# A change to a kernel

A Trainium2 kernel in Tile for eight cores. Each change is traced through the code before it is run; then its result is given, and at the end why.

## The inputs

From the reference program:

~~~python
D_MODEL = 1024
BATCH = 1
SEQ = 512
DEPTH = 1
ATTN_HEADS = 8
ATTN_HEAD_DIM = D_MODEL // 16
ATTN_WIDTH = ATTN_HEADS * ATTN_HEAD_DIM
RET_HEADS = 4
RET_HEAD_DIM = D_MODEL // 8
RET_WIDTH = RET_HEADS * RET_HEAD_DIM
MIX_WIDTH = ATTN_WIDTH + RET_WIDTH
N_IN_SLICES = 7
MOBA_BLOCK = 256
MOBA_TOPK = 3
Q_BLOCK = 128
RET_CHUNK = 256
REL_BUCKETS = 32
REL_MAX_DIST = 128
ROPE_BASE = 10000.0
N_GROUPS = 4
EXPERTS_PER_GROUP = 8
N_EXPERTS = N_GROUPS * EXPERTS_PER_GROUP
D_EXPERT = D_MODEL // 2
TOP_K_INNER = 2
ALPHA = (2.0 * DEPTH) ** 0.25
BETA = (8.0 * DEPTH) ** -0.25
LN_EPS = 1e-5
kernel_name = "hymba_moba_retnet_hmoe_deepnorm"
_drawn_inputs = setup_float32
def setup_float32(seed: int = 0) -> dict:
    key = jax.random.key(0)
    ks = jax.random.split(key, 16)
    f32 = jnp.float32
    x = jax.random.normal(ks[0], (BATCH, SEQ, D_MODEL), f32)
    w_in = jax.random.normal(ks[1], (DEPTH, D_MODEL, N_IN_SLICES * ATTN_WIDTH), f32) * D_MODEL ** -0.5
    col = jnp.arange(N_IN_SLICES * ATTN_WIDTH) // ATTN_WIDTH
    v_cols = (col == 2) | (col == 5)
    w_in = w_in * jnp.where(v_cols, BETA, 1.0).astype(f32)
    attn_out_gain = 1.0 + 0.02 * jax.random.normal(ks[2], (DEPTH, ATTN_WIDTH), f32)
    rel_bias_table = 0.5 * jax.random.normal(ks[3], (REL_BUCKETS, ATTN_HEADS), f32)
    w_out = jax.random.normal(ks[4], (DEPTH, MIX_WIDTH, D_MODEL), f32) * MIX_WIDTH ** -0.5 * BETA
    ln1_g = 1.0 + 0.02 * jax.random.normal(ks[5], (DEPTH, D_MODEL), f32)
    ln1_b = 0.02 * jax.random.normal(ks[6], (DEPTH, D_MODEL), f32)
    w_router_group = jax.random.normal(ks[7], (DEPTH, D_MODEL, N_GROUPS), f32) * D_MODEL ** -0.5
    b_router_group = 0.01 * jax.random.normal(ks[8], (DEPTH, N_GROUPS), f32)
    w_router_expert = jax.random.normal(ks[9], (DEPTH, D_MODEL, N_EXPERTS), f32) * D_MODEL ** -0.5
    b_router_expert = 0.01 * jax.random.normal(ks[10], (DEPTH, N_EXPERTS), f32)
    w_gate_up = jax.random.normal(ks[11], (DEPTH, N_EXPERTS, D_MODEL, 2 * D_EXPERT), f32) * D_MODEL ** -0.5 * BETA
    w_down = jax.random.normal(ks[12], (DEPTH, N_EXPERTS, D_EXPERT, D_MODEL), f32) * D_EXPERT ** -0.5 * BETA
    ln2_g = 1.0 + 0.02 * jax.random.normal(ks[13], (DEPTH, D_MODEL), f32)
    ln2_b = 0.02 * jax.random.normal(ks[14], (DEPTH, D_MODEL), f32)
    return {"x": x, "w_in": w_in, "attn_out_gain": attn_out_gain, "rel_bias_table": rel_bias_table,
            "w_out": w_out, "ln1_g": ln1_g, "ln1_b": ln1_b, "w_router_group": w_router_group,
            "b_router_group": b_router_group, "w_router_expert": w_router_expert,
            "b_router_expert": b_router_expert, "w_gate_up": w_gate_up, "w_down": w_down,
            "ln2_g": ln2_g, "ln2_b": ln2_b}
def setup_float32(seed=0):
    import zlib
    import numpy as np
    out = dict(_drawn_inputs(seed))
    spreads = {}
    factors = {'attn_out_gain': 23.628,
     'ln1_b': 2.678,
     'b_router_group': 63.271,
     'b_router_expert': 56.269,
     'ln2_g': 7.446,
     'ln2_b': 7.87}
    for name, (base, spread) in spreads.items():
        noise = np.random.default_rng([zlib.crc32(name.encode()), seed]).standard_normal(out[name].shape)
        drawn = base * np.exp(spread * noise) if base else spread * noise
        out[name] = __import__('jax').numpy.asarray(drawn.astype(out[name].dtype))
    for name, factor in factors.items():
        out[name] = (out[name] * factor).astype(out[name].dtype)
    return out
def setup_inputs():
    return {k: jnp.asarray(v).astype(jnp.bfloat16) for k, v in setup_float32(0).items()}
~~~

## The kernel

This version passes the check below. Lines that stand in the diff are not repeated here, as marked.

~~~python
import math
import numpy as np
import ml_dtypes
import concourse.bass as bass
from concourse import mybir
BF = mybir.dt.bfloat16
F32 = mybir.dt.float32
U32 = mybir.dt.uint32
I32 = mybir.dt.int32
ALU = mybir.AluOpType
ACT = mybir.ActivationFunctionType
AX = mybir.AxisListType
ET = mybir.EngineType
GROUPS = [list(range(8))]
ALPHA = 2.0 ** 0.25
# ... lines 16 to 26 stand in the diff
    c["ident"] = np.eye(128, dtype=np.float32).astype(bf)
    c["anti"] = np.eye(128, dtype=np.float32)[::-1].copy().astype(bf)
    half = 64
    inv = 10000.0 ** (-np.arange(half, dtype=np.float64) / half)
    ang = np.arange(512, dtype=np.float64)[None, :] * inv[:, None]
    cos = np.cos(ang)
    sin = np.sin(ang)
    rope = np.zeros((128, 2, 512), np.float64)
    rope[:64, 0] = cos
    rope[64:, 0] = cos
    rope[:64, 1] = sin
# ... lines 38 to 49 stand in the diff
    dist = 255 - np.arange(384)
    n = np.maximum(dist, 0)
    nf = np.maximum(n, 1).astype(np.float32)
    large = 16 + (np.log(nf / np.float32(16)) / np.float32(math.log(128 / 16)) * np.float32(16)).astype(np.int32)
    large = np.minimum(large, 31)
    bucket = np.where(n < 16, n, large)
    oh = np.zeros((32, 384), np.float32)
    oh[bucket, np.arange(384)] += 1.0
    oh[31] -= 1.0
    c["boh"] = oh.astype(bf)
    c["bmask"] = np.where(dist < 0, NEG, 0.0).astype(np.float32)[None, :]
    pair = np.zeros((128, 128), np.float32)
    for a in range(128):
        for b in range(128):
            if a % 64 == b % 64:
                pair[a, b] = 1.0
    c["pair"] = pair
    tri = np.zeros((128, 2, 128), np.float32)
    for a in range(128):
        for b in range(128):
            if a // 64 == b // 64:
                tri[a, 1, b] = 1.0
# ... lines 72 to 78 stand in the diff
    out = outs[0]
    V, S, T, G = nc.vector, nc.scalar, nc.tensor, nc.gpsimd
    cst = {k: nc.inline_tensor(v, name="c_" + k) for k, v in _consts().items()}
    pid = nc.partition_id()
    x = ins["x"][0]
    win = ins["w_in"][0].rearrange("(k p) (s c) -> p k s c", p=128, s=7)
    with tc.sbuf_pool(name="sb", bufs=1) as sb, tc.psum_pool(name="ps", bufs=8) as pp, \
            tc.sbuf_pool(name="wk", bufs=2) as wk:
        def bank(dt=F32):
            n = 512 if dt == F32 else 1024
            return pp.tile([128, n], dt, name="bank", tag="bank")
# ... lines 90 to 162 stand in the diff
        V.tensor_tensor(out=urow[:], in0=pv[0:1, 0:384], in1=bmask[:], op=ALU.add)
        udr = nc.dram_tensor("u_scratch", [1, 384], BF)
        G.dma_start(out=udr[:, :], in_=urow[:])
# ... lines 166 to 171 stand in the diff
            for k in range(8):
                T.transpose(pt[:, 128 * k:128 * k + 128], x4[:, i, 128 * k:128 * k + 128], ident[:])
            src = pt[:].rearrange("p (k t) -> p k t", k=8)
            if i % 2 == 0:
                V.tensor_copy(xT[:, :, 128 * i:128 * i + 128], src)
            else:
                S.copy(xT[:, :, 128 * i:128 * i + 128], src)
        pqk = bank()
        for k in range(8):
            T.matmul(pqk[:], lhsT=wqk[:, k].rearrange("p a b -> p (a b)"), rhs=xT[:, k], start=(k == 0), stop=(k == 7))
        qT = sb.tile([64, 512], BF, name="qT")
        kT = sb.tile([64, 512], BF, name="kT")
        S.mul(qT[:], pqk[0:64, :], 0.125)
        V.tensor_copy(kT[:], pqk[64:128, :])
        vv = sb.tile([128, 4, 128], BF, name="vv")
        snd = sb.tile([128, 4, 192], BF, name="snd")
        th = sb.tile([128, 4, 64], F32, name="th")
        for i in range(4):
            pvv = bank()
            for k in range(8):
                T.matmul(pvv[:, 0:192], lhsT=xT[:, k, 128 * i:128 * i + 128],
                         rhs=wv[:, k].rearrange("p a b -> p (a b)"), start=(k == 0), stop=(k == 7))
            V.tensor_copy(vv[:, i], pvv[:, 0:128])
            S.activation(th[:, i], pvv[:, 128:192], ACT.Tanh, scale=0.5)
            V.tensor_scalar(th[:, i], th[:, i], 0.5, 0.5, op0=ALU.mult, op1=ALU.add)
            V.tensor_tensor(out=snd[:, i, 128:192], in0=th[:, i], in1=pvv[:, 128:192], op=ALU.mult)
        rT = []
        for j in range(2):
# ... lines 200 to 209 stand in the diff
            V.tensor_tensor(out=b[64:128], in0=raw[0:64], in1=rope[0:64, 1], op=ALU.mult)
            V.tensor_tensor(out=r[:], in0=a[:], in1=b[:], op=ALU.add)
            rT.append(r)
        rqT, rkT = rT
        for i in range(4):
            n = 128 * (i + 1)
            ps = bank()
            T.matmul(ps[:, 0:n], lhsT=qT[:, 128 * i:128 * i + 128], rhs=kT[:, 0:n], start=True, stop=False)
            if i == 0:
                T.matmul(ps[:, 0:128], lhsT=anti[:], rhs=toe[:, 128:256], start=False, stop=True)
            else:
                T.matmul(ps[:, n - 256:n], lhsT=anti[:], rhs=toe[:], start=False, stop=True)
            nm = wk.tile([128, 1], F32, name="nm")
            V.tensor_reduce(out=nm[:], in_=ps[:, 0:n], axis=AX.X, op=ALU.max, negate=True)
            pe = wk.tile([128, 512], BF, name="pe")
            rs = wk.tile([128, 1], F32, name="rs")
            S.activation(pe[:, 0:n], ps[:, 0:n], ACT.Exp, bias=nm[:], scale=1.0, accum_out=rs[:])
            V.reciprocal(rs[:], rs[:])
            ptp = bank(BF)
            for j in range(i + 1):
                T.transpose(ptp[:, 128 * j:128 * j + 128], pe[:, 128 * j:128 * j + 128], ident[:])
            pts = wk.tile([128, 512], BF, name="pts")
            V.tensor_copy(pts[:, 0:n], ptp[:, 0:n])
            po = bank()
            for j in range(i + 1):
                T.matmul(po[:, 0:64], lhsT=pts[:, 128 * j:128 * j + 128], rhs=vv[:, j, 0:64], start=(j == 0), stop=(j == i))
            V.tensor_scalar(snd[:, i, 0:64], po[:, 0:64], rs[:], None, op0=ALU.mult)
        sT = []
        for j in range(4):
            n = 512 - 128 * j
            ps = bank()
            T.matmul(ps[:, 0:n], lhsT=rkT[:, 128 * j:128 * j + 128], rhs=rqT[:, 128 * j:512], start=True, stop=True)
            st = sb.tile([128, n], BF, name=f"sT{j}")
            V.scalar_tensor_tensor(out=st[:, 0:128], in0=ps[:, 0:128], scalar=dec[:, j:j + 1], in1=causal[:],
                                   op0=ALU.mult, op1=ALU.mult)
            if n > 128:
                S.activation(st[:, 128:n], ps[:, 128:n], ACT.Copy, scale=dec[:, j:j + 1])
            sT.append(st)
        for i in range(4):
            po = bank()
            for j in range(i + 1):
# ... lines 251 to 263 stand in the diff
        V.tensor_scalar(ssq[:], ssq[:], 1.0 / 512, EPS, op0=ALU.mult, op1=ALU.add)
        G.tensor_tensor(out=ssq[:], in0=ssq[:], in1=mhalf[0:64, 0:1], op=ALU.pow)
# ... lines 266 to 272 stand in the diff
            V.bn_aggr(mv[:, h], st6[:, h])
        rstd = sb.tile([64, 4], F32, name="rstd")
        V.tensor_scalar(rstd[:], mv[:, :, 1], EPS, None, op0=ALU.add)
        G.tensor_tensor(out=rstd[:], in0=rstd[:], in1=mhalf[0:64, :], op=ALU.pow)
        rn = sb.tile([64, 4, 128], F32, name="rn", tag="r_")
        for h in range(4):
            V.tensor_scalar(rn[:, h], retc[:, h], mv[:, h, 0:1], rstd[:, h:h + 1], op0=ALU.subtract, op1=ALU.mult)
        V.tensor_tensor(out=cat[:, 512:1024].rearrange("p (r f) -> p r f", r=8),
                        in0=rn[:].rearrange("p h (r f) -> p (h r) f", r=2), in1=rcv[:, :, 128:192], op=ALU.mult)
        pct = bank(BF)
        for k in range(8):
            T.transpose(pct[:, 64 * k:64 * k + 64], cat[:, 128 * k:128 * k + 128], ident[0:64, 0:64])
        catT = sb.tile([128, 8, 64], BF, name="catT")
        for k in range(4):
            V.tensor_tensor(out=catT[:, k], in0=pct[:, 64 * k:64 * k + 64],
                            in1=gain[:, k:k + 1].to_broadcast([128, 64]), op=ALU.mult)
        S.copy(catT[:, 4:8].rearrange("p k t -> p (k t)"), pct[:, 256:512])
        pm = bank()
        for k in range(8):
            for h in range(2):
                T.matmul(pm[64 * h:64 * h + 64, :], lhsT=catT[:, k], rhs=wo[:, k, 512 * h:512 * h + 512],
                         start=(k == 0), stop=(k == 7))
        def layer_norm(src, add, g, b, tag):
            r = sb.tile([128, 512], F32, name="r_" + tag, tag="r_")
            st = sb.tile([128, 2], F32, name="st_" + tag, tag="st_")
            V.scalar_tensor_tensor(out=r[:], in0=src[:], scalar=ALPHA, in1=add[:], op0=ALU.mult, op1=ALU.add,
                                   accum_out=st[:, 0:1])
            j2 = sb.tile([128, 512], F32, name="j_" + tag, tag="j_")
            S.activation(j2[:], r[:], ACT.Square, accum_out=st[:, 1:2])
            pst = bank()
            T.matmul(pst[:, 0:2], lhsT=pairm[:], rhs=st[:], start=True, stop=True)
            mm = sb.tile([128, 2], F32, name="mm_" + tag, tag="mm_")
            V.tensor_scalar(mm[:], pst[:, 0:2], 1.0 / 1024, None, op0=ALU.mult)
            var = sb.tile([128, 1], F32, name="var_" + tag, tag="var_")
            V.tensor_tensor(out=var[:], in0=mm[:, 0:1], in1=mm[:, 0:1], op=ALU.mult)
            V.scalar_tensor_tensor(out=var[:], in0=mm[:, 1:2], scalar=EPS, in1=var[:], op0=ALU.add, op1=ALU.subtract)
            G.tensor_tensor(out=var[:], in0=var[:], in1=mhalf[:, 0:1], op=ALU.pow)
            V.tensor_scalar(r[:], r[:], mm[:, 0:1], var[:], op0=ALU.subtract, op1=ALU.mult)
            V.tensor_tensor(out=r[:], in0=r[:], in1=g[:], op=ALU.mult)
            o = sb.tile([128, 512], BF, name="o_" + tag)
            V.tensor_tensor(out=o[:], in0=r[:], in1=b[:], op=ALU.add)
            return o
        hb = layer_norm(xown, pm, lnp["ln1_g"], lnp["ln1_b"], "ln1")
        pht = bank(BF)
        for c in range(4):
            T.transpose(pht[:, 128 * c:128 * c + 128], hb[:, 128 * c:128 * c + 128], ident[:])
        hT = sb.tile([128, 4, 128], BF, name="hT")
        V.tensor_copy(hT[:].rearrange("p c t -> p (c t)"), pht[:, 0:512])
        plg = bank()
        for o in range(2):
            for kk in range(8):
                h, c = kk // 4, kk % 4
                T.matmul(plg[64 * o:64 * o + 64, 0:36], lhsT=hT[:, c, 64 * h:64 * h + 64], rhs=wrt[:, kk],
                         start=(kk == 0), stop=(kk == 7))
        lg = sb.tile([128, 40], F32, name="lg")
# ... lines 328 to 335 stand in the diff
        V.max_index(gi8[:], g8[:], lg[:, 0:8])
        gif = sb.tile([128, 1], F32, name="gif")
        V.tensor_copy(gif[:], gi8[:, 0:1])
        ngm = sb.tile([128, 1], F32, name="ngm")
        V.tensor_scalar(ngm[:], g8[:, 0:1], -1.0, None, op0=ALU.mult)
        gex = sb.tile([128, 4], F32, name="gex")
        gsum = sb.tile([128, 1], F32, name="gsum")
        S.activation(gex[:], lg[:, 0:4], ACT.Exp, bias=ngm[:], scale=1.0, accum_out=gsum[:])
        pen = sb.tile([128, 4], F32, name="pen")
        V.tensor_scalar(pen[:], iota32[:, 0:4], gif[:], NEG, op0=ALU.not_equal, op1=ALU.mult)
        el = sb.tile([128, 4, 8], F32, name="el")
        V.tensor_tensor(out=el[:], in0=lg[:, 8:40].rearrange("p (g e) -> p g e", g=4),
                        in1=pen[:].unsqueeze(2).to_broadcast([128, 4, 8]), op=ALU.add)
        e8 = sb.tile([128, 8], F32, name="e8")
        ei8 = sb.tile([128, 8], U32, name="ei8")
        elf = el[:].rearrange("p g e -> p (g e)")
        V.max(e8[:], elf)
        V.max_index(ei8[:], e8[:], elf)
        eif = sb.tile([128, 2], F32, name="eif")
        V.tensor_copy(eif[:], ei8[:, 0:2])
        dd = sb.tile([128, 1], F32, name="dd")
        V.tensor_tensor(out=dd[:], in0=e8[:, 1:2], in1=e8[:, 0:1], op=ALU.subtract)
        ex = sb.tile([128, 1], F32, name="ex")
        S.activation(ex[:], dd[:], ACT.Exp)
        den = sb.tile([128, 1], F32, name="den")
        V.scalar_tensor_tensor(out=den[:], in0=ex[:], scalar=1.0, in1=gsum[:], op0=ALU.add, op1=ALU.mult)
        w1 = sb.tile([128, 1], F32, name="w1")
        V.reciprocal(w1[:], den[:])
        w2 = sb.tile([128, 1], F32, name="w2")
        V.tensor_tensor(out=w2[:], in0=w1[:], in1=ex[:], op=ALU.mult)
        W = sb.tile([128, 32], F32, name="W")
        W2 = sb.tile([128, 32], F32, name="W2")
        V.tensor_scalar(W[:], iota32[:], eif[:, 0:1], w1[:], op0=ALU.is_equal, op1=ALU.mult)
        V.tensor_scalar(W2[:], iota32[:], eif[:, 1:2], w2[:], op0=ALU.is_equal, op1=ALU.mult)
# ... lines 370 to 497 stand in the diff
~~~

## The check

Each version is built for the chip and then run in the instruction-level simulator with its race detector on. The run must end, and the outputs must be finite and agree with the reference within bounds. A version can fail by a data race, a semaphore race, a deadlock, NaN or inf, wrong values, a read of memory that it has not written, or a refusal by the build. The simulator fills memory that was never written with NaN and refuses most reads of bytes that still belong to an earlier tile. Tile gives a tile its slot at its first write; tiles of one tag take their slots in the order in which the code first writes them, while other ready work may be reordered; a deadlock over slots is found when the kernel is built.

## Change 1, to the kernel above

~~~diff
--- before.py
+++ after.py
@@ -16,11 +16,7 @@
 EPS = 1e-5
 NEG = -1.0e30
 def input_shard_spec():
-    eight = ("core_a", "core_b", "hbm")
-    return {
-        "w_gate_up": (None, eight, None, None),
-        "w_down": (None, eight, None, None),
-    }
+    return {}
 def _consts():
     bf = ml_dtypes.bfloat16
     c = {}
@@ -38,12 +34,13 @@
     rope[64:, 1] = -sin
     c["rope"] = rope.astype(np.float32).astype(bf)
     gam = 1.0 - np.exp(np.linspace(math.log(1.0 / 32), math.log(1.0 / 512), 4))
-    dec = np.zeros((8, 128, 8), np.float64)
+    dec = np.zeros((8, 128, 9), np.float64)
     t = np.arange(512).reshape(4, 128)
     for core in range(8):
         g = gam[core // 2]
         dec[core, :, 0:4] = (g ** (-(t - 256.0)) * (128.0 ** -0.5)).T
         dec[core, :, 4:8] = (g ** (t - 256.0)).T
+        dec[core, :, 8] = core
     c["decay"] = dec.astype(np.float32)
     kk = np.arange(128)
     c["causal"] = (kk[None, :] >= kk[:, None]).astype(np.float32).astype(bf)
@@ -72,7 +69,8 @@
                 if a < b:
                     tri[a, 0, b] = 1.0
     c["tri"] = tri.astype(bf)
-    c["iota"] = np.broadcast_to(np.arange(64, dtype=np.float32)[None, :], (128, 64)).copy()
+    c["iota"] = np.broadcast_to(np.arange(32, dtype=np.float32)[None, :], (128, 32)).copy()
+    c["iota1"] = np.broadcast_to(np.arange(1, 129, dtype=np.float32)[None, :], (128, 128)).astype(bf)
     return c
 def kernel(tc, ins, outs):
     nc = tc.nc
@@ -90,73 +88,27 @@
         def bcast(ap, n):
             return bass.AP(ap.tensor, ap.offset, [[0, n], [1, ap.shape[-1]]])
         ident = sb.tile([128, 128], BF, name="ident")
+        tabc = sb.tile([32, 1], BF, name="tabc")
+        def cload(name, shape, dt, eng=None):
+            t = sb.tile(shape, dt, name="k_" + name, tag="k_" + name)
+            (eng or S).dma_start(out=t[:], in_=cst[name][tuple(slice(None) for _ in shape)])
+            return t
+        x4 = sb.tile([128, 4, 1024], BF, name="x4", tag="bigA")
+        nc.sync.dma_start(out=tabc[:], in_=ins["rel_bias_table"][:, bass.ds(pid, 1)])
+        boh = cload("boh", [32, 384], BF)
+        bmask = cload("bmask", [1, 384], F32)
         S.dma_start(out=ident[:], in_=cst["ident"][:, :])
-        x4 = sb.tile([128, 4, 1024], BF, name="x4", tag="bigA")
         for i in range(4):
             S.dma_start(out=x4[:, i], in_=x[128 * i:128 * (i + 1), :])
-        wqk = sb.tile([128, 8, 2, 64], BF, name="wqk")
+        wqk = sb.tile([128, 8, 2, 64], BF, name="wqk", tag="wqk")
         wv = sb.tile([128, 8, 3, 64], BF, name="wv", tag="t4b")
         wr = sb.tile([128, 8, 2, 128], BF, name="wr", tag="t4a")
         for j, s in enumerate((0, 1)):
             nc.sync.dma_start(out=wqk[:, :, j], in_=win[:, :, s, bass.ds(pid * 64, 64)])
-        tabc = sb.tile([32, 1], BF, name="tabc")
-        nc.sync.dma_start(out=tabc[:], in_=ins["rel_bias_table"][:, bass.ds(pid, 1)])
         for j, s in enumerate((2, 5, 6)):
             nc.sync.dma_start(out=wv[:, :, j], in_=win[:, :, s, bass.ds(pid * 64, 64)])
         for j, s in enumerate((3, 4)):
             nc.sync.dma_start(out=wr[:, :, j], in_=win[:, :, s, bass.ds((pid // 2) * 128, 128)])
-        dec = sb.tile([128, 8], F32, name="dec")
-        nc.sync.dma_start(out=dec[:], in_=cst["decay"][bass.ds(pid, 1)].rearrange("o p f -> (o p) f"))
-        def cload(name, shape, dt):
-            t = sb.tile(shape, dt, name="k_" + name)
-            nc.sync.dma_start(out=t[:], in_=cst[name][tuple(slice(None) for _ in shape)])
-            return t
-        boh = cload("boh", [32, 384], BF)
-        bmask = cload("bmask", [1, 384], F32)
-        anti = cload("anti", [128, 128], BF)
-        rope = cload("rope", [128, 2, 512], BF)
-        causal = cload("causal", [128, 128], BF)
-        pairm = cload("pair", [128, 128], F32)
-        tri = cload("tri", [128, 2, 128], BF)
-        iota = cload("iota", [128, 64], F32)
-        wo = sb.tile([128, 8, 1024], BF, name="wo")
-        nc.sync.dma_start(out=wo[:], in_=ins["w_out"][0].rearrange("(k p) d -> p k d", p=128))
-        xo = x.rearrange("(i r a) (h f) -> r h a i f", i=4, r=8, h=2)
-        xown = sb.tile([128, 512], BF, name="xown")
-        for h in range(2):
-            nc.sync.dma_start(out=xown[64 * h:64 * h + 64],
-                              in_=xo[bass.ds(pid, 1), h].rearrange("r a i f -> (r a) i f"))
-        gain = sb.tile([128, 4], BF, name="gain")
-        nc.sync.dma_start(out=gain[:], in_=ins["attn_out_gain"][0].rearrange("(k p) -> p k", p=128))
-        lnp = {}
-        for nm in ("ln1_g", "ln1_b", "ln2_g", "ln2_b"):
-            t = sb.tile([128, 512], BF, name="p_" + nm)
-            for h in range(2):
-                nc.sync.dma_start(out=t[64 * h:64 * h + 64],
-                                  in_=bcast(ins[nm][0:1, 512 * h:512 * h + 512], 64))
-            lnp[nm] = t
-        wrt = sb.tile([128, 8, 36], BF, name="wrt")
-        nc.sync.dma_start(out=wrt[:, :, 0:4], in_=ins["w_router_group"][0].rearrange("(k p) e -> p k e", p=128))
-        nc.sync.dma_start(out=wrt[:, :, 4:36], in_=ins["w_router_expert"][0].rearrange("(k p) e -> p k e", p=128))
-        brt = sb.tile([128, 36], BF, name="brt")
-        nc.sync.dma_start(out=brt[:, 0:4], in_=bcast(ins["b_router_group"][0:1, :], 128))
-        nc.sync.dma_start(out=brt[:, 4:36], in_=bcast(ins["b_router_expert"][0:1, :], 128))
-        gu = [sb.tile([128, 8, 1024], BF, name=f"gu{e}") for e in range(4)]
-        dn = [sb.tile([128, 4, 1024], BF, name=f"dn{e}") for e in range(4)]
-        chain = []
-        def paced(o, i):
-            d = nc.sync.dma_start(out=o, in_=i)
-            if len(chain) >= 2:
-                tc.add_manual_dep(d.ins, chain[-2].ins.name,
-                                  mybir.DependencyInfo(mybir.DependencyClass.Sync, mybir.DependencyReason.DATA),
-                                  reason="pace")
-            chain.append(d)
-        for e in range(4):
-            wg = ins["w_gate_up"][0, e].rearrange("(k p) f -> p k f", p=128)
-            wd = ins["w_down"][0, e].rearrange("(k p) f -> p k f", p=128)
-            paced(gu[e][:, 0:4], wg[:, 0:4])
-            paced(gu[e][:, 4:8], wg[:, 4:8])
-            paced(dn[e][:], wd)
         pv = bank()
         T.matmul(pv[0:1, 0:384], lhsT=tabc[:], rhs=boh[:], start=True, stop=True)
         urow = sb.tile([1, 384], BF, name="urow")
@@ -166,6 +118,57 @@
         toe = sb.tile([128, 256], BF, name="toe")
         base = udr[:, :]
         G.dma_start(out=toe[:], in_=bass.AP(base.tensor, base.offset, [[1, 128], [1, 256]]))
+        anti = cload("anti", [128, 128], BF)
+        rope = cload("rope", [128, 2, 512], BF)
+        causal = cload("causal", [128, 128], BF)
+        dec = sb.tile([128, 9], F32, name="dec")
+        nc.sync.dma_start(out=dec[:], in_=cst["decay"][bass.ds(pid, 1)].rearrange("o p f -> (o p) f"))
+        chain = []
+        def paced(o, i, depth=3):
+            d = nc.sync.dma_start(out=o, in_=i)
+            if len(chain) >= depth:
+                tc.add_manual_dep(d.ins, chain[-depth].ins.name,
+                                  mybir.DependencyInfo(mybir.DependencyClass.Sync, mybir.DependencyReason.DATA),
+                                  reason="pace")
+            chain.append(d)
+        wo = sb.tile([128, 8, 1024], BF, name="wo", tag="big16")
+        wov = ins["w_out"][0].rearrange("(k p) d -> p k d", p=128)
+        for q in range(4):
+            paced(wo[:, 2 * q:2 * q + 2], wov[:, 2 * q:2 * q + 2])
+        xo = x.rearrange("(i r a) (h f) -> r h a i f", i=4, r=8, h=2)
+        xown = sb.tile([128, 512], BF, name="xown")
+        for h in range(2):
+            nc.sync.dma_start(out=xown[64 * h:64 * h + 64],
+                              in_=xo[bass.ds(pid, 1), h].rearrange("r a i f -> (r a) i f"))
+        gain = sb.tile([128, 4], BF, name="gain")
+        G.dma_start(out=gain[:], in_=ins["attn_out_gain"][0].rearrange("(k p) -> p k", p=128))
+        lnp = {}
+        for nm in ("ln1_g", "ln1_b", "ln2_g", "ln2_b"):
+            t = sb.tile([128, 512], BF, name="p_" + nm)
+            for h in range(2):
+                G.dma_start(out=t[64 * h:64 * h + 64], in_=bcast(ins[nm][0:1, 512 * h:512 * h + 512], 64))
+            lnp[nm] = t
+        wrt = sb.tile([128, 8, 36], BF, name="wrt")
+        G.dma_start(out=wrt[:, :, 0:4], in_=ins["w_router_group"][0].rearrange("(k p) e -> p k e", p=128))
+        G.dma_start(out=wrt[:, :, 4:36], in_=ins["w_router_expert"][0].rearrange("(k p) e -> p k e", p=128))
+        brt = sb.tile([128, 36], BF, name="brt")
+        G.dma_start(out=brt[:, 0:4], in_=bcast(ins["b_router_group"][0:1, :], 128))
+        G.dma_start(out=brt[:, 4:36], in_=bcast(ins["b_router_expert"][0:1, :], 128))
+        pairm = cload("pair", [128, 128], F32, nc.sync)
+        tri = cload("tri", [128, 2, 128], BF, nc.sync)
+        iota = cload("iota", [128, 32], F32, nc.sync)
+        iota1 = cload("iota1", [128, 128], BF, nc.sync)
+        gu = [sb.tile([128, 8, 1024], BF, name=f"gu{e}") for e in range(4)]
+        dn = [sb.tile([128, 4, 1024], BF, name=f"dn{e}") for e in range(4)]
+        def load_expert(g, d, idx):
+            wg = ins["w_gate_up"][0, bass.ds(idx, 1)].rearrange("o (k p) f -> p (o k) f", p=128)
+            wd = ins["w_down"][0, bass.ds(idx, 1)].rearrange("o (k p) f -> p (o k) f", p=128)
+            for q in range(4):
+                paced(g[:, 2 * q:2 * q + 2], wg[:, 2 * q:2 * q + 2])
+            for q in range(2):
+                paced(d[:, 2 * q:2 * q + 2], wd[:, 2 * q:2 * q + 2])
+        for e in range(4):
+            load_expert(gu[e], dn[e], pid * 4 + e)
         xT = sb.tile([128, 8, 512], BF, name="xT", tag="bigB")
         for i in range(4):
             pt = bank(BF)
@@ -200,10 +203,10 @@
             pr = bank()
             for k in range(8):
                 T.matmul(pr[:], lhsT=wr[:, k, j], rhs=xT[:, k], start=(k == 0), stop=(k == 7))
-            raw = sb.tile([128, 512], BF, name=f"raw{j}", tag="raw")
+            raw = wk.tile([128, 512], BF, name="pe")
             S.copy(raw[:], pr[:])
-            a = sb.tile([128, 512], BF, name=f"ra{j}", tag="ra")
-            b = sb.tile([128, 512], BF, name=f"rb{j}", tag="rb")
+            a = wk.tile([128, 512], BF, name="pts")
+            b = wk.tile([128, 512], BF, name="hid")
             r = sb.tile([128, 512], BF, name=f"rT{j}")
             V.tensor_tensor(out=a[:], in0=raw[:], in1=rope[:, 0], op=ALU.mult)
             V.tensor_tensor(out=b[0:64], in0=raw[64:128], in1=rope[64:128, 1], op=ALU.mult)
@@ -251,13 +254,13 @@
                 T.matmul(po[:, 0:64], lhsT=sT[j][:, 128 * (i - j):128 * (i - j) + 128], rhs=vv[:, j, 64:128],
                          start=(j == 0), stop=(j == i))
             V.tensor_scalar(snd[:, i, 64:128], po[:, 0:64], dec[:, 4 + i:5 + i], None, op0=ALU.mult)
-        rcv = sb.tile([64, 8, 192], BF, name="rcv")
+        rcv = sb.tile([64, 8, 192], BF, name="rcv", tag="t4b")
         with tc.collective(replica_groups=GROUPS, shared_outs=[rcv[:]], sems=1) as cc:
             inc = cc.remote_dma_broadcast_einops(rcv[:], snd[:], remote_sem=cc.sems[0], rearrange="R (S a) i f -> S (a i) R f")
             cc.wait_inc(cc.sems[0], inc, acquire=[rcv[:]])
         mhalf = sb.tile([128, 4], F32, name="mhalf")
         G.memset(mhalf[:], -0.5)
-        cat = sb.tile([64, 1024], BF, name="cat")
+        cat = sb.tile([64, 1024], BF, name="cat", tag="t4a")
         junk = sb.tile([64, 512], F32, name="junk", tag="j_")
         ssq = sb.tile([64, 1], F32, name="ssq")
         S.activation(junk[:].rearrange("p (r f) -> p r f", r=8), rcv[:, :, 0:64], ACT.Square, accum_out=ssq[:])
@@ -266,7 +269,7 @@
         V.tensor_scalar(cat[:, 0:512].rearrange("p (r f) -> p r f", r=8), rcv[:, :, 0:64], ssq[:], None, op0=ALU.mult)
         mv = sb.tile([64, 4, 2], F32, name="mv")
         st6 = sb.tile([64, 4, 6], F32, name="st6")
-        retc = sb.tile([64, 4, 128], BF, name="retc")
+        retc = sb.tile([64, 4, 128], BF, name="retc", tag="k_rope")
         V.tensor_copy(retc[:].rearrange("p h (r f) -> p (h r) f", r=2), rcv[:, :, 64:128])
         for h in range(4):
             V.bn_stats(st6[:, h], retc[:, h])
@@ -328,8 +331,7 @@
         V.memset(lg[:, 4:8], NEG)
         V.tensor_tensor(out=lg[:, 0:4], in0=plg[:, 0:4], in1=brt[:, 0:4], op=ALU.add)
         V.tensor_tensor(out=lg[:, 8:40], in0=plg[:, 4:36], in1=brt[:, 4:36], op=ALU.add)
-        iota32 = sb.tile([128, 32], F32, name="iota32")
-        V.tensor_copy(iota32[:], iota[:, 0:32])
+        iota32 = iota
         g8 = sb.tile([128, 8], F32, name="g8")
         gi8 = sb.tile([128, 8], U32, name="gi8")
         V.max(g8[:], lg[:, 0:8])
@@ -370,128 +372,207 @@
         V.tensor_tensor(out=W[:], in0=W[:], in1=W2[:], op=ALU.add)
         hall = sb.tile([128, 8, 512], BF, name="hall", tag="bigC")
         wall = sb.tile([128, 8, 4], F32, name="wall")
-        with tc.collective(replica_groups=GROUPS, shared_outs=[hall[:], wall[:]], sems=2) as cc:
+        wev = sb.tile([128, 8, 32], F32, name="wev")
+        with tc.collective(replica_groups=GROUPS, shared_outs=[hall[:], wall[:], wev[:]], sems=3) as cc:
+            i1 = cc.remote_dma_broadcast_einops(wall[:], W[:], remote_sem=cc.sems[1], rearrange="R p (S e) -> S p R e")
+            i2 = cc.remote_dma_broadcast_einops(wev[:], W[:], remote_sem=cc.sems[2], repeat="R p f -> S p R f")
             i0 = cc.remote_dma_broadcast_einops(hall[:], hb[:], remote_sem=cc.sems[0], repeat="R p f -> S p R f")
-            i1 = cc.remote_dma_broadcast_einops(wall[:], W[:], remote_sem=cc.sems[1], rearrange="R p (S e) -> S p R e")
+            cc.wait_inc(cc.sems[1], i1, acquire=[wall[:]])
+            cc.wait_inc(cc.sems[2], i2, acquire=[wev[:]])
             cc.wait_inc(cc.sems[0], i0, acquire=[hall[:]])
-            cc.wait_inc(cc.sems[1], i1, acquire=[wall[:]])
-        M = sb.tile([128, 8, 4], BF, name="M")
-        V.tensor_scalar(M[:], wall[:], 0.0, None, op0=ALU.is_gt)
-        wbf = sb.tile([128, 8, 4], BF, name="wbf")
-        V.tensor_copy(wbf[:], wall[:])
-        Mf = M[:].rearrange("p r e -> p (r e)")
-        ppos = bank()
-        T.matmul(ppos[:, 0:32], lhsT=tri[:, 0], rhs=Mf, start=True, stop=False)
-        for r in range(7):
-            T.matmul(ppos[:, 4 * (r + 1):32].rearrange("p (a e) -> p a e", e=4), lhsT=tri[:, 1],
-                     rhs=M[:, r:r + 1].to_broadcast([128, 7 - r, 4]), start=False, stop=(r == 6))
-        ptot = bank()
-        for r in range(8):
-            T.matmul(ptot[:, 0:4], lhsT=tri[:, 1], rhs=M[:, r], start=(r == 0), stop=(r == 7))
-        posm = sb.tile([128, 8, 4], F32, name="posm")
-        V.tensor_scalar(posm[:], M[:], -1024.0, 1024.0, op0=ALU.mult, op1=ALU.add)
-        V.tensor_tensor(out=posm[:], in0=posm[:], in1=ppos[:, 0:32].rearrange("p (r e) -> p r e", e=4), op=ALU.add)
-        nch = sb.tile([128, 4], F32, name="nch")
-        cnt_i = sb.tile([128, 4], I32, name="cnt_i")
-        V.tensor_scalar(nch[:], ptot[:, 0:4], -1.0, 0.0, op0=ALU.add, op1=ALU.max)
-        V.tensor_copy(cnt_i[:], nch[:])
-        zs = sb.tile([128, 8, 512], BF, name="zs", tag="bigA")
-        def gather_gu(e, pos_e, hid):
-            oh = wk.tile([128, 8, 64], BF, name="oh")
-            V.tensor_tensor(out=oh[:], in0=iota[:].unsqueeze(1).to_broadcast([128, 8, 64]),
-                            in1=pos_e.unsqueeze(2).to_broadcast([128, 8, 64]), op=ALU.is_equal)
+        def positions(w, ne, tag):
+            M = sb.tile([128, 8, ne], BF, name="M" + tag)
+            V.tensor_scalar(M[:], w[:], 0.0, None, op0=ALU.is_gt)
+            ppos = bank()
+            T.matmul(ppos[:, 0:8 * ne], lhsT=tri[:, 0], rhs=M[:].rearrange("p r e -> p (r e)"), start=True, stop=False)
+            for r in range(7):
+                T.matmul(ppos[:, ne * (r + 1):8 * ne].rearrange("p (a e) -> p a e", e=ne), lhsT=tri[:, 1],
+                         rhs=M[:, r:r + 1].to_broadcast([128, 7 - r, ne]), start=False, stop=(r == 6))
+            pos = sb.tile([128, 8, ne], F32, name="pos" + tag)
+            V.scalar_tensor_tensor(out=pos[:], in0=ppos[:, 0:8 * ne].rearrange("p (r e) -> p r e", e=ne), scalar=1.0,
+                                   in1=M[:], op0=ALU.add, op1=ALU.mult)
+            return M, pos
+        _, pos4 = positions(wall, 4, "b")
+        posb = sb.tile([128, 8, 4], BF, name="posbf")
+        V.tensor_scalar(posb[:], pos4[:], 200.0, None, op0=ALU.min)
+        wbf = sb.tile([64, 8, 4], BF, name="wbf")
+        V.tensor_copy(wbf[:], wall[0:64])
+        def onehot(pos, w, ne, tag):
+            n = 128 // ne
+            oh = wk.tile([128, 8, ne, n], BF, name="oh")
+            V.tensor_tensor(out=oh[:], in0=iota1[:, 0:n].unsqueeze(1).unsqueeze(1).to_broadcast([128, 8, ne, n]),
+                            in1=pos.unsqueeze(3).to_broadcast([128, 8, ne, n]), op=ALU.is_equal)
+            ohw = wk.tile([64, 8, 128], BF, name="ohw")
+            G.tensor_tensor(out=ohw[:].rearrange("p r (e n) -> p r e n", e=ne), in0=oh[0:64],
+                            in1=w.unsqueeze(3).to_broadcast([64, 8, ne, n]), op=ALU.mult)
+            return oh, ohw
+        def gather(oh):
             pxa, pxb = bank(), bank()
             for c in range(4):
                 for r in range(8):
                     for h, px in ((0, pxa), (1, pxb)):
-                        T.matmul(px[:, 64 * c:64 * c + 64], lhsT=hall[64 * h:64 * h + 64, r, 128 * c:128 * c + 128],
-                                 rhs=oh[64 * h:64 * h + 64, r], start=(r == 0), stop=(r == 7))
-            xt = wk.tile([128, 8, 64], BF, name="xt")
-            S.copy(xt[:, 0:4].rearrange("p k t -> p (k t)"), pxa[:, 0:256])
-            V.tensor_copy(xt[:, 4:8].rearrange("p k t -> p (k t)"), pxb[:, 0:256])
-            pg = bank()
+                        T.matmul(px[:, 128 * c:128 * c + 128], lhsT=hall[64 * h:64 * h + 64, r, 128 * c:128 * c + 128],
+                                 rhs=oh[64 * h:64 * h + 64, r].rearrange("p e n -> p (e n)"),
+                                 start=(r == 0), stop=(r == 7))
+            xt = wk.tile([128, 8, 128], BF, name="xt")
+            S.copy(xt[:, 0:4].rearrange("p k t -> p (k t)"), pxa[:])
+            V.tensor_copy(xt[:, 4:8].rearrange("p k t -> p (k t)"), pxb[:])
+            return xt
+        def scatmat(ohw, sc):
+            psc = bank(BF)
+            for r in range(8):
+                T.transpose(psc[:, 64 * r:64 * r + 64], ohw[:, r], ident[0:64, 0:64])
+            V.tensor_copy(sc, psc[:, 0:512])
+        def gate_up(xt, gs):
+            n = 128 // len(gs)
+            pg, pu = bank(), bank()
             for f in range(8):
-                for k in range(8):
-                    T.matmul(pg[:, 64 * f:64 * f + 64], lhsT=gu[e][:, k, 128 * f:128 * f + 128], rhs=xt[:, k],
-                             start=(k == 0), stop=(k == 7))
-            tg = wk.tile([128, 256], F32, name="tg")
-            S.activation(tg[:], pg[:, 0:256], ACT.Tanh, scale=0.5)
-            t2 = wk.tile([128, 256], F32, name="t2")
-            V.scalar_tensor_tensor(out=t2[:], in0=tg[:], scalar=1.0, in1=pg[:, 0:256], op0=ALU.add, op1=ALU.mult)
-            V.scalar_tensor_tensor(out=hid[:].rearrange("p f t -> p (f t)"), in0=t2[:], scalar=0.5, in1=pg[:, 256:512],
+                p = pg if f < 4 else pu
+                for q, g in enumerate(gs):
+                    o = 128 * (f % 4) + n * q
+                    for k in range(8):
+                        T.matmul(p[:, o:o + n], lhsT=g[:, k, 128 * f:128 * f + 128], rhs=xt[:, k, n * q:n * q + n],
+                                 start=(k == 0), stop=(k == 7))
+            tg = wk.tile([128, 512], F32, name="tg")
+            S.activation(tg[:], pg[:], ACT.Tanh, scale=0.5)
+            t2 = tg
+            V.scalar_tensor_tensor(out=t2[:], in0=tg[:], scalar=1.0, in1=pg[:], op0=ALU.add, op1=ALU.mult)
+            hid = wk.tile([128, 512], BF, name="hid")[:].rearrange("p (f t) -> p f t", f=4)
+            V.scalar_tensor_tensor(out=hid.rearrange("p f t -> p (f t)"), in0=t2[:], scalar=0.5, in1=pu[:],
                                    op0=ALU.mult, op1=ALU.mult)
-            return oh
-        def down(e, hid, oh, y, sc):
-            py = bank()
+            return hid
+        def down(hid, ds_, y):
+            n = 128 // len(ds_)
+            py = [bank(), bank()]
             for f in range(4):
                 for h in range(2):
-                    T.matmul(py[64 * h:64 * h + 64, :], lhsT=hid[:, f], rhs=dn[e][:, f, 512 * h:512 * h + 512],
-                             start=(f == 0), stop=(f == 3))
-            pw = bank()
-            for h in range(2):
-                for r in range(8):
-                    T.matmul(pw[64 * h:64 * h + 64, 0:1], lhsT=oh[0:64, r], rhs=wbf[0:64, r, e:e + 1],
-                             start=(r == 0), stop=(r == 7))
-            ws = wk.tile([128, 1], F32, name="ws")
-            V.tensor_copy(ws[:], pw[:, 0:1])
-            S.activation(y, py[:], ACT.Copy, scale=ws[:])
-            psc = bank(BF)
-            for h in range(2):
-                for r in range(8):
-                    T.transpose(psc[64 * h:64 * h + 64, 64 * r:64 * r + 64], oh[0:64, r], ident[0:64, 0:64])
-            V.tensor_copy(sc, psc[:, 0:512])
-        yall = sb.tile([128, 4, 512], BF, name="yall", tag="t4a")
-        scall = sb.tile([128, 4, 512], BF, name="scall", tag="t4b")
-        ys, scs = [], []
-        for e in range(4):
-            hid = wk.tile([128, 4, 64], BF, name="hid")
-            oh = gather_gu(e, posm[:, :, e], hid)
-            y, sc = yall[:, e], scall[:, e]
-            down(e, hid, oh, y, sc)
-            ys.append(y)
-            scs.append(sc)
-        def scatter(ylist, slist, accumulate):
+                    for q, d in enumerate(ds_):
+                        T.matmul(py[h][n * q:n * q + n, :], lhsT=hid[:, f, n * q:n * q + n],
+                                 rhs=d[:, f, 512 * h:512 * h + 512], start=(f == 0), stop=(f == 3))
+            S.copy(y[:, 0:512], py[0][:])
+            V.tensor_copy(y[:, 512:1024], py[1][:])
+        zsa = sb.tile([128, 2, 8, 256], BF, name="zsa", tag="bigA")
+        zs = [zsa[:, q] for q in range(2)]
+        def scatter(units, q, accumulate):
             for r in range(8):
-                pz = [bank(), bank()]
-                for h in range(2):
-                    for q in range(len(ylist)):
-                        T.matmul(pz[h][64 * h:64 * h + 64, :], lhsT=slist[q][64 * h:64 * h + 64, 64 * r:64 * r + 64],
-                                 rhs=ylist[q][64 * h:64 * h + 64, :], start=(q == 0), stop=(q == len(ylist) - 1))
-                for h in range(2):
-                    o = zs[64 * h:64 * h + 64, r]
-                    i = pz[h][64 * h:64 * h + 64, :]
-                    if accumulate:
-                        V.tensor_tensor(out=o, in0=i, in1=o, op=ALU.add)
-                    elif h == 0:
-                        V.tensor_copy(o, i)
-                    else:
-                        S.copy(o, i)
-        scatter(ys, scs, False)
-        for e in range(4):
-            cnt = nc.values_load(cnt_i[0:1, e:e + 1], min_val=0, max_val=512)
-            pos_x = sb.tile([128, 8], F32, name=f"posx{e}")
-            V.tensor_copy(pos_x[:], posm[:, :, e])
-            with tc.For_i(0, cnt // 64, 1) as it:
-                V.tensor_scalar(pos_x[:], pos_x[:], -64.0, None, op0=ALU.add)
-                hid = wk.tile([128, 4, 64], BF, name="hidx")
-                oh = gather_gu(e, pos_x[:], hid)
-                y = wk.tile([128, 512], BF, name="yx")
-                sc = wk.tile([128, 512], BF, name="scx")
-                down(e, hid, oh, y[:], sc[:])
-                scatter([y], [sc], True)
-        zr = sb.tile([128, 8, 512], BF, name="zr", tag="bigB")
-        with tc.collective(replica_groups=GROUPS, shared_outs=[zr[:]], sems=1) as cc:
-            inc = cc.remote_dma_broadcast_einops(zr[:], zs[:], remote_sem=cc.sems[0], rearrange="R p S f -> S p R f")
-            cc.wait_inc(cc.sems[0], inc, acquire=[zr[:]])
+                pz = bank()
+                for u, (y, sc) in enumerate(units):
+                    for h in range(2):
+                        T.matmul(pz[64 * h:64 * h + 64, 0:256], lhsT=sc[:, 64 * r:64 * r + 64],
+                                 rhs=y[:, 512 * h + 256 * q:512 * h + 256 * q + 256],
+                                 start=(u == 0), stop=(u == len(units) - 1))
+                if accumulate:
+                    V.tensor_tensor(out=zs[q][:, r], in0=pz[:, 0:256], in1=zs[q][:, r], op=ALU.add)
+                elif r % 2 == 0:
+                    V.tensor_copy(zs[q][:, r], pz[:, 0:256])
+                else:
+                    S.copy(zs[q][:, r], pz[:, 0:256])
+        y01 = sb.tile([128, 2, 1024], BF, name="y01", tag="t4a")
+        ys = [y01[:, 0], y01[:, 1], sb.tile([128, 1024], BF, name="y2", tag="wqk")[:]]
+        sc3 = sb.tile([128, 3, 512], BF, name="sc3", tag="t4b")
+        scs = [sc3[:, u] for u in range(3)]
+        Mx, posx = positions(wev, 32, "x")
+        ptot = bank()
+        for r in range(8):
+            T.matmul(ptot[:, 0:32], lhsT=tri[:, 1], rhs=Mx[:, r], start=(r == 0), stop=(r == 7))
+        xc = sb.tile([128, 32], F32, name="xc")
+        V.tensor_scalar(xc[:], ptot[:, 0:32], 64.0, None, op0=ALU.is_gt)
+        for lim in (192.0, 320.0, 448.0):
+            V.scalar_tensor_tensor(out=xc[:], in0=ptot[:, 0:32], scalar=lim, in1=xc[:], op0=ALU.is_gt, op1=ALU.add)
+        ones = sb.tile([128, 32], F32, name="ones")
+        G.memset(ones[:], 1.0)
+        incl = sb.tile([128, 32], F32, name="incl")
+        V.tensor_tensor_scan(incl[:], ones[:], xc[:], 0.0, ALU.mult, ALU.add)
+        toti = sb.tile([128, 1], I32, name="toti")
+        V.tensor_copy(toti[:], incl[:, 31:32])
+        def item(jcol, rd):
+            def t(n, dt=F32):
+                return sb.tile([128, n], dt, name=f"it{rd}_{n}_{len(made)}")
+            made = []
+            def mk(n, dt=F32):
+                v = t(n, dt)
+                made.append(v)
+                return v
+            cmp = mk(32)
+            ej = mk(1)
+            V.tensor_scalar(cmp[:], incl[:], jcol, 0.0, op0=ALU.is_le, op1=ALU.add, accum_out=ej[:])
+            cm2 = mk(32)
+            exj = mk(1)
+            V.scalar_tensor_tensor(out=cm2[:], in0=incl[:], scalar=jcol, in1=xc[:], op0=ALU.is_le, op1=ALU.mult,
+                                   accum_out=exj[:])
+            eji = mk(1, I32)
+            V.tensor_scalar(eji[:], ej[:], 31.0, None, op0=ALU.min)
+            off = mk(1)
+            V.tensor_tensor(out=off[:], in0=jcol, in1=exj[:], op=ALU.subtract)
+            V.tensor_scalar(off[:], off[:], 128.0, 64.0, op0=ALU.mult, op1=ALU.add)
+            sel = mk(32)
+            V.tensor_scalar(sel[:], iota[:], ej[:], None, op0=ALU.is_equal)
+            selb = sel[:].unsqueeze(1).to_broadcast([128, 8, 32])
+            tmp = sb.tile([128, 8, 32], F32, name=f"tmp{rd}", tag="tmp")
+            V.tensor_tensor(out=tmp[:], in0=posx[:], in1=selb, op=ALU.mult)
+            ps = mk(8)
+            V.tensor_reduce(out=ps[:], in_=tmp[:], axis=AX.X, op=ALU.add)
+            pb = sb.tile([128, 8, 1], BF, name=f"pb{rd}")
+            V.tensor_scalar(pb[:].rearrange("p r o -> p (r o)"), ps[:], off[:], 200.0, op0=ALU.subtract, op1=ALU.min)
+            tmw = tmp[0:64]
+            V.tensor_tensor(out=tmw, in0=wev[0:64], in1=sel[0:64].unsqueeze(1).to_broadcast([64, 8, 32]), op=ALU.mult)
+            wx = sb.tile([64, 8], F32, name=f"wx{rd}")
+            V.tensor_reduce(out=wx[:], in_=tmw, axis=AX.X, op=ALU.add)
+            wxb = sb.tile([64, 8, 1], BF, name=f"wxb{rd}")
+            V.tensor_copy(wxb[:].rearrange("p r o -> p (r o)"), wx[:])
+            return eji, pb, wxb
+        gx = sb.tile([128, 8, 1024], BF, name="gx", tag="big16")
+        dx = sb.tile([128, 4, 1024], BF, name="dx", tag="bigB")
+        eji, pbx, wxb = item(dec[:, 8:9], 0)
+        ev = nc.values_load(eji[0:1, 0:1], engines=[ET.SP], min_val=0, max_val=31)
+        load_expert(gx, dx, ev)
+        ohs = [onehot(posb[:, :, 0:2], wbf[:, :, 0:2], 2, "a"), onehot(posb[:, :, 2:4], wbf[:, :, 2:4], 2, "b")]
+        xts = [gather(ohs[0][0]), gather(ohs[1][0])]
+        hids = [gate_up(xts[0], gu[0:2])]
+        scatmat(ohs[0][1], scs[0])
+        scatmat(ohs[1][1], scs[1])
+        ohx, ohwx = onehot(pbx[:], wxb[:], 1, "x")
+        xtx = gather(ohx)
+        down(hids[0], dn[0:2], ys[0])
+        hids.append(gate_up(xts[1], gu[2:4]))
+        scatmat(ohwx, scs[2])
+        down(hids[1], dn[2:4], ys[1])
+        hidx = gate_up(xtx, [gx])
+        down(hidx, [dx], ys[2])
+        units = [(ys[u], scs[u]) for u in range(3)]
+        for q in range(2):
+            scatter(units, q, False)
+        tot = nc.values_load(toti[0:1, 0:1], min_val=0, max_val=16)
+        with tc.If(tot > 8):
+            j2 = sb.tile([128, 1], F32, name="j2")
+            V.tensor_scalar(j2[:], dec[:, 8:9], 8.0, None, op0=ALU.add)
+            eji2, pb2, wxb2 = item(j2[:], 1)
+            ev2 = nc.values_load(eji2[0:1, 0:1], engines=[ET.SP], min_val=0, max_val=31)
+            chain.clear()
+            load_expert(gx, dx, ev2)
+            oh2, ohw2 = onehot(pb2[:], wxb2[:], 1, "y")
+            xt2 = gather(oh2)
+            scatmat(ohw2, scs[2])
+            hid2 = gate_up(xt2, [gx])
+            down(hid2, [dx], ys[2])
+            for q in range(2):
+                scatter([(ys[2], scs[2])], q, True)
+        zra = sb.tile([128, 2, 8, 256], BF, name="zra", tag="bigB")
+        zr = [zra[:, q] for q in range(2)]
         pf = bank()
-        for r in range(8):
-            T.matmul(pf[:], lhsT=ident[:], rhs=zr[:, r], start=(r == 0), stop=(r == 7))
+        with tc.collective(replica_groups=GROUPS, shared_outs=[zra[:]], sems=2) as cc:
+            for q in range(2):
+                inc = cc.remote_dma_broadcast_einops(zr[q], zs[q], remote_sem=cc.sems[q], rearrange="R p S f -> S p R f")
+                cc.wait_inc(cc.sems[q], inc, acquire=[zr[q]])
+        for q in range(2):
+            for r in range(8):
+                T.matmul(pf[:, 256 * q:256 * q + 256], lhsT=ident[:], rhs=zr[q][:, r], start=(r == 0), stop=(r == 7))
         ob = layer_norm(hb, pf, lnp["ln2_g"], lnp["ln2_b"], "ln2")
         fin = sb.tile([128, 8, 512], BF, name="fin", tag="bigC")
         with tc.collective(replica_groups=GROUPS, shared_outs=[fin[:]], sems=1) as cc:
             inc = cc.remote_dma_broadcast_einops(fin[:], ob[:], remote_sem=cc.sems[0], repeat="R p f -> S p R f")
             cc.wait_inc(cc.sems[0], inc, acquire=[fin[:]])
-        ov = out[0].rearrange("(i r a) (h f) -> h r a i f", i=4, r=8, h=2)
+        ov = out[0].rearrange("(i r a) (h f) -> h a i r f", i=4, r=8, h=2)
         for h in range(2):
-            for r in range(8):
-                (nc.sync if r % 2 else nc.scalar).dma_start(out=ov[h, r], in_=fin[64 * h:64 * h + 64, r])
+            (nc.sync if h else nc.scalar).dma_start(
+                out=ov[h], in_=fin[64 * h:64 * h + 64].rearrange("(a i) r f -> a i r f", i=4))
~~~

### Trace

1. Hunks, in the diff's order.
 - `input_shard_spec` becomes empty. `dec` gets column 8 holding the core number. `iota` shrinks to 32 and `iota1` holds 1..128 in bf16.
 - Loads move between the SP, ACT and GpSimd queues, and `paced` gets depth 3.
 - Shared tags: `wo`/`gx` (big16), `wqk`/`y2`, `wv`/`rcv`/`sc3` (t4b), `wr`/`cat`/`y01` (t4a), rope/`retc` (k_rope).
 - Rope temporaries take the `wk` tags pe, pts and hid.
 - `wev` and a third semaphore are added. `positions`, `onehot`, `gather`, `scatmat`, `gate_up`, `down`, `scatter` and `item` replace the `For_i` overflow loop.
 - `zsa`/`zra` are split in two halves, and the output uses two DMAs instead of sixteen.

2. Expert loads. With no sharding, `w_gate_up` is whole on each core, and `pid * 4 + e` gives 0..31. In `"o (k p) f -> p (o k) f"`, o has size 1, so the shapes are [128,8,1024] and [128,4,1024], cut in pieces of two. Every expert index lies inside 32. Each paced load waits on the load three before it, so no edge points forward. `chain.clear()` inside the `If` removes edges across the block. No cycle.

3. Shared single slots, by first write.
 - big16: `wo` is last read in the `pm` matmuls; `gx` is written by `load_expert(gx, dx, ev)`, much later in code. `wo`'s readers do not depend on `gx`.
 - bigB: `xT`, `dx`, `zra`. The last `dx` reader is `down(hid2, [dx], ys[2])` in the `If`, and `zra` follows it.
 - t4b: `rcv` is last read in the `cat` product, before `scatmat` writes `sc3`. t4a: `cat` is last read by its transposes, before `y01`.
 - wqk to `y2` and rope to `retc` follow the same shape; `retc` follows the receive, which needs `rT`.
 No slot waits on a later writer.

4. `wk` slots, two per tag. `oh`: a and b fill both; the third (`ohx`) needs a free, and a is read by `gather(ohs[0][0])` and by the multiply into `ohw`, both earlier in code. `ohw`: the third follows both `scatmat` calls. `xt`: `xtx` follows `gate_up(xts[0], ...)`. `hid`: the third from `gate_up`, `hidx`, follows `down(hids[0], ...)`. `tg` is consumed inside its own call. Each closes by code order.

5. Is there room? The growth is large, so bytes per partition, small tiles at 32.
 - `gu` 65536, `dn` 32768, big16 16384, bigA/B/C 24576, t4a 4096, t4b 3072, wqk 2048: 148480.
 - Early constants (ident, tabc, boh, bmask, urow, toe, anti, rope, causal, dec): 6496, giving 154976.
 - xown, gain, lnp, wrt, brt, pair, tri, iota, iota1: 7232, giving 162208.
 - qT, kT, vv, snd, th, rT, sT: 10240, giving 172448.
 - j_, r_, catT, two o tiles and hT 8192; lg, st6, el, W, W2 and 22 small tiles 1344: 181984.
 - wall through toti 3424, two items 1280, `tmp` 1024, j2 32: 187744.
 - `wk`: 2 × (1024·3 + 2048·4) = 22528, plus 128 for nm and rs: 210400.
 The Trainium skill on SBUF leaves about 208 KiB, 212992 bytes. It fits by about 2.5 KiB.

6. PSUM.
 - `ppos` uses 256 columns for `ne=32`; one start covers all of them, then later matmuls add.
 - `gather`: h=0 goes to `pxa` and h=1 to `pxb`, so the two row halves use different banks.
 - `gate_up`: eight k steps finish one column group before the next start. The PSUM page of the Trainium skill says a start clears bits over the bank, not data, so finished groups survive.
 - `down`: q=0 writes partitions 0–63 and q=1 64–127, in different quadrants, so interleaved starts over f do not meet. `scatter` interleaves h over the same quadrant split.
 - `pf`: columns 0–255 finish before 256–511 start.
 No group is lost.

7. Positions. `pos` is (exclusive rank + 1)·M, so 0 when unselected and 1.. when selected. `posb` is capped at 200, exact in bf16, and compared with 1..64. Zero matches nothing; ranks above 64 are left to items. Thresholds 64, 192, 320, 448 give ceil((c−64)/128), which is 4 at 512. With 1024 assignments, one item costs at least 65, so at most 15 items exist. Cores take j and j+8, which covers 16.

8. `item` by hand. With `incl` = 0,1,1,3 and j=1: `ej`=3, `exj`=1, `off`=(1−1)·128+64=64, so ranks 65..192 become 1..128. With j=2: `off`=192. When j passes the total: `ej`=32, `sel` is all zero, `pb` ≤ −64 matches nothing, `wx`=0, and the index is clamped to 31. Unused items add zero from finite data. The `accum_out` of the `ALU.mult` form must be a sum for `exj`; `layer_norm` shows such an accumulator only with op1 add. The Trainium skill does not say which operation accumulates, so this remains a small risk.

9. Operands. `onehot` uses three free dims, [8, ne, n], beside the partitions; the VectorE scalar page names three 3-D patterns for this form, and the partition count is carried separately. GpSimd gets only SBUF operands. VectorE inputs start at partition 0 in every new two-input operation. `wbf` and `wxb` have 64 partitions, matching `oh[0:64]`.

10. Collectives. `wall`, `wev` and `hall` each have their own semaphore and wait, and all are acquired before `positions` and `gather`. In the `zra` loop each half uses `cc.sems[q]`, and every core runs the same send and wait. No increment can meet another wait.

11. The `If`. `tot` is computed from the same `wev` on every core and the block holds no collective, so no peer can be stranded. It rewrites `gx`, `dx`, `ys[2]` and `scs[2]`, whose first readers precede it, and adds into `zs`, already written in full by the first `scatter`.

12. Output DMA. `fin[...]` is viewed as `"(a i) r f -> a i r f"`: 16 steps of four partitions, then 4 of one. The DMA page of the Trainium skill warns that a later dim stepping partitions mis-addresses. Does it here? The two dims are adjacent and in order, so they fold exactly to 64 unit-step partitions. On the DRAM side i (131072) equals 8·r (16384), so (i r) folds to 32. Row a·4+i matches the earlier layout. Whether the builder folds the view is not visible, so this stays open as a risk.

13. Weighing. No certain fault was found. The riskiest new access is the output view of step 12, which holds if `(a i)` folds back to 64 contiguous partitions; next come the accumulator of step 8 and the narrow space of step 5. The forecast is a pass; if it fails, wrong values are likeliest.

Verdict before the run: it passes the check (chance of passing: 69 in 100).

### Result

The version read memory that it had not written, or went out of bounds.

~~~text
concourse.bass_interp.WorkerFailure: Worker process crashed during simulation: 1 (exit code 1), 2 (exit code 1), 3 (exit code 1), 5 (exit code 1), 6 (exit code 1), 7 (exit code 1), 8 (exit code 1)
Worker 1 raised ValueError: fin_1828: access pattern [[16384, 16], [512, 32], [1, 512]] at element offset 262144, with 2-byte elements, spans bytes [0, 32768) of each partition, counted from the tensor's first byte there, but the tensor's bytes there are [0, 8192). On trn2 a run past the end does not wrap into the next partition: it lands on whatever is allocated after the tensor in the same one. Keep the access inside the tensor, or allocate one tensor that covers the whole range
(The other workers' errors are in this exception's `raised`, and on stderr.)
~~~

## Trying a fix

The message refuses an access to `fin`. Each partition of `fin` holds 8·512 bf16 elements, 8192 bytes. Offset 262144 is 64·4096, so this is the h=1 slice. In `"(a i) r f -> a i r f"`, `a` steps 4·4096 = 16384, count 16, and `i` steps 4096. Since 4096 is 8·512, `i` folds with `r` into `[512, 32]`, which spans 32·512·2 = 32768 bytes of one partition. Step 12 expected `(a i)` to fold into 64 partitions instead. The changed output loop set this off. The partition must come from the leading dimension alone, with `r` inside its row. The repair fixes `r` per transfer, as the passing kernel did.

~~~diff
--- before.py
+++ after.py
@@ -573,6 +573,6 @@
             inc = cc.remote_dma_broadcast_einops(fin[:], ob[:], remote_sem=cc.sems[0], repeat="R p f -> S p R f")
             cc.wait_inc(cc.sems[0], inc, acquire=[fin[:]])
-        ov = out[0].rearrange("(i r a) (h f) -> h a i r f", i=4, r=8, h=2)
+        ov = out[0].rearrange("(i r a) (h f) -> h r a i f", i=4, r=8, h=2)
         for h in range(2):
-            (nc.sync if h else nc.scalar).dma_start(
-                out=ov[h], in_=fin[64 * h:64 * h + 64].rearrange("(a i) r f -> a i r f", i=4))
+            for r in range(8):
+                (nc.sync if r % 2 else nc.scalar).dma_start(out=ov[h, r], in_=fin[64 * h:64 * h + 64, r])
~~~

Each source is now 64 partitions by 512 contiguous elements, and the destination order a, i matches partition 4a+i. This form passed before the change, and it needs no new tile or slot. The sixteen transfers write disjoint output blocks. The failed access is the last stage, so earlier stages probably ran. What remains is a wrong value hidden so far, with the accumulator in `item` the main doubt. A pass is likely. Chance of passing: 88 in 100.

The patched version passed the check.

The pass confirms that the output loop was the fault, and the patch cures it; the patched version was not run on a chip. It gives up one part of the change, the output in two DMAs instead of sixteen. The printed code shows no other place to mend.

## Why change 1 failed

The deciding rule is on the DMA page of the Trainium skill: an SBUF side takes its partition from dim 0 alone, and later steps are applied inside that partition's row. Before the change, `in_=fin[64 * h:64 * h + 64, r]` kept to it: dim 0 stepped one row, and the split into a and i stood only on the DRAM side. On a chip the failing form would be harmful: the page, measured on trn2, says that it builds, runs and mis-addresses.

The trace in hindsight. Step 12 stood on the right line, cited the right warning and leaned the wrong way: "they fold exactly to 64 unit-step partitions". That the steps of a and i fold in `fin` was assumed, though the step left open whether the builder does it. It computed that on the DRAM side "(i r) folds to 32", where a, with a step of 1024, cannot fold with i, but did not ask whether i and r also fold in `fin`. As written, the view has i stepping whole partitions behind a leading a, the form that the cited warning forbids. Step 13 ranked this access first yet forecast a pass, and guessed wrong values as the alternative, where the simulator bounds each partition's bytes.

The doubts left in steps 5 and 8 (space, the `accum_out` of the `ALU.mult` form) concern lines that the patched version keeps, and its pass settles them for this check only.

To carry over. When a change merges several DMAs by splitting an SBUF tile's partition axis with `rearrange`, write out the steps: if any dim after the first steps one or more whole rows of the tile, the DMA reads or writes on inside one partition, so slice the partitions plainly and put the split on the DRAM side.
